# A change to a kernel

A Trainium2 kernel in Tile. Each change is traced through the code before it is run; then its result is given, and at the end why.

## The inputs

From the reference program:

~~~python
D_MODEL = 1024
BATCH = 1
SEQ = 256
DEPTH = 2
HEAD_DIM = 64
DIL_GROUPS = ((128, 1), (512, 4), (2048, 16))
DIL_HEADS_PER_GROUP = 4
DIL_HEADS = DIL_HEADS_PER_GROUP * len(DIL_GROUPS)
DIL_WIDTH = DIL_HEADS * HEAD_DIM
DIL_OUT = DIL_HEADS_PER_GROUP * HEAD_DIM
HYENA_WIDTH = 512
HYENA_ORDER = 2
HYENA_BANDS = 16
HYENA_EMB = 2 * HYENA_BANDS + 1
HYENA_HIDDEN = 64
HYENA_DECAY_MIN = -math.log(1e-2) / 1.5
HYENA_DECAY_MAX = -math.log(1e-2) / 0.3
SHORT_CONV = 3
HY_IN = (HYENA_ORDER + 1) * HYENA_WIDTH
SWA_Q_HEADS = 8
SWA_KV_HEADS = 2
SWA_RADIUS = 128
SWA_BLOCK = 128
SWA_WIDTH = SWA_Q_HEADS * HEAD_DIM
SWA_IN = (SWA_Q_HEADS + 2 * SWA_KV_HEADS) * HEAD_DIM
N_BRANCHES = 3
GATE_IN = N_BRANCHES * D_MODEL
IN_SPLITS = (3 * DIL_WIDTH, 3 * DIL_WIDTH + HY_IN, 3 * DIL_WIDTH + HY_IN + SWA_IN)
IN_WIDTH = 3 * DIL_WIDTH + HY_IN + SWA_IN + GATE_IN
ROPE_THETA = 10000.0
PEER_HEADS = 8
PEER_KEYS = 128
PEER_EXPERTS = PEER_KEYS * PEER_KEYS
PEER_QUERY = 256
~~~

The reference program's inputs, by name, type and shape:

~~~text
x: float32 [1, 256, 1024]
c: float32 [1, 1024]
w_ada: float32 [2, 1024, 6144]
b_ada: float32 [2, 6144]
w_in: float32 [2, 1024, 7680]
conv_w: float32 [2, 3, 1536]
conv_b: float32 [2, 1536]
hy_w1: float32 [2, 33, 64]
hy_b1: float32 [2, 64]
hy_w2: float32 [2, 64, 64]
hy_b2: float32 [2, 64]
hy_w3: float32 [2, 64, 2048]
hy_freq: float32 [2, 2, 64]
hy_log_decay: float32 [2, 2048]
hy_bias: float32 [2, 2, 512]
attn_sink: float32 [2, 8]
w_branch_a: float32 [2, 256, 1024]
w_branch_b: float32 [2, 512, 1024]
w_branch_c: float32 [2, 512, 1024]
w_out: float32 [2, 1024, 1024]
ln_g: float32 [2, 2, 1024]
ln_b: float32 [2, 2, 1024]
peer_wq: float32 [2, 1024, 2048]
peer_keys: float32 [2, 8, 2, 128, 128]
peer_u: float32 [2, 16384, 1024]
peer_v: float32 [2, 16384, 1024]
~~~

## The kernel

This version passes the check below. Parts that the changes do not touch are left out, as marked.

~~~python
import math
from contextlib import ExitStack
import numpy as np
import concourse.bass as bass
from concourse import mybir
F32 = mybir.dt.float32
F32R = mybir.dt.float32r
BF16 = mybir.dt.bfloat16
F16 = mybir.dt.float16
U32 = mybir.dt.uint32
AF = mybir.ActivationFunctionType
ALU = mybir.AluOpType
AX = mybir.AxisListType
PSUM = bass.MemoryType.PSUM
DEPTH = 2
ALPHA = (2 * DEPTH) ** 0.25
# ... lines 17 to 26 stand in the diff
def two_pi_parts():
    c1 = 6.28125
    c2 = float(np.float32(np.round((TWO_PI - c1) * 2.0 ** 21) / 2.0 ** 21))
    c3 = float(np.float32(TWO_PI - c1 - c2))
    return c1, c2, c3
class Stream:
    def __init__(self, nc, raw_pool, part_pool, bufs, ahead):
        self.nc, self.raw_pool, self.part_pool = nc, raw_pool, part_pool
        self.bufs, self.ahead = bufs, ahead
# ... lines 36 to 38 left out
    def add(self, key, ap, split="v"):
        self.items.append((key, ap, split))
    def _load(self):
        while self.n_load < len(self.items):
            i = self.n_load
            j = i - self.bufs
# ... lines 45 to 67 left out
        for _ in range(n):
            if self.n_split < min(self.pos + self.bufs, len(self.items)):
                self._split()
    def get(self, key, ahead=None):
        i = self.pos
        assert self.items[i][0] == key, (self.items[i][0], key)
        self.raw.pop(i - 1, None)
        self.parts.pop(i - 1, None)
        while self.n_split <= min(i + (self.ahead if ahead is None else ahead), len(self.items) - 1):
            if not self._split():
                assert self.n_split > i
                break
        self._load()
        self.pos += 1
        return self.parts[i] if self.items[i][2] else self.raw[i]
class Background:
    def __init__(self):
        self.queue = []
    def add(self, gen):
        self.queue.append(gen)
    def pump(self, n=1):
        for _ in range(n):
            while self.queue:
                try:
                    next(self.queue[0])
                    break
                except StopIteration:
                    self.queue.pop(0)
            if not self.queue:
                return
    def drain(self):
        while self.queue:
            self.pump()
class Trunk:
    def __init__(self, tc, ctx, a, out):
        self.tc, self.ctx, self.a, self.out = tc, ctx, a, out
        nc = self.nc = tc.nc
        self.const = ctx.enter_context(tc.tile_pool(name="const", bufs=1))
        self.keep = ctx.enter_context(tc.tile_pool(name="keep", bufs=1))
        self.rawp = ctx.enter_context(tc.tile_pool(name="rawp", bufs=3))
        self.hip = ctx.enter_context(tc.tile_pool(name="hip", bufs=3))
        self.wk = ctx.enter_context(tc.tile_pool(name="wk", bufs=6))
        self.sm = ctx.enter_context(tc.tile_pool(name="sm", bufs=2))
        self.pj = ctx.enter_context(tc.tile_pool(name="pj", bufs=2, space=PSUM))
        self.bgp = ctx.enter_context(tc.tile_pool(name="bgp", bufs=3, space=PSUM))
        self.op = ctx.enter_context(tc.tile_pool(name="op", bufs=1, space=PSUM))
# ... lines 114 to 126 stand in the diff
        wl = wl.rearrange("p (k n) -> p k n", k=nk)
        for kk in range(nk):
            if kk and mid:
                mid()
            k = k0 + kk
            for T in Ts:
                s = slice(T * 128, T * 128 + 128)
# ... lines 134 to 136 left out
    def feat_mm(self, ps, xh, xl, hl, mid=None):
        wh, wl = hl
        wh = wh.rearrange("p (k n) -> p k n", k=8)
        wl = wl.rearrange("p (k n) -> p k n", k=8)
        for k in range(8):
            if k == 4 and mid:
                mid()
            for j, (m, x) in enumerate(((wh, xh), (wh, xl), (wl, xh))):
                self.nc.tensor.matmul(ps, m[:, k, :], x[:, k, :],
                                      start=(k == 0 and j == 0), stop=(k == 7 and j == 2))
    def rsqrt(self, out, v, eps, tmp):
        nc = self.nc
        nc.vector.tensor_scalar(out=tmp, in0=v, scalar1=eps, scalar2=None, op0=ALU.add)
        nc.scalar.activation(out=tmp, in_=tmp, func=AF.Ln)
        nc.scalar.activation(out=out, in_=tmp, func=AF.Exp, scale=-0.5)
        nc.vector.scalar_tensor_tensor(out=tmp, in0=v, scalar=eps, in1=out, op0=ALU.add, op1=ALU.mult)
        nc.vector.tensor_tensor(out=tmp, in0=tmp, in1=out, op=ALU.mult)
        nc.vector.tensor_scalar(out=tmp, in0=tmp, scalar1=-0.5, scalar2=1.5, op0=ALU.mult, op1=ALU.add)
        nc.vector.tensor_tensor(out=out, in0=out, in1=tmp, op=ALU.mult)
    def setup(self):
        nc, a = self.nc, self.a
        c = self.const
        self.left = ExitStack()
        self.su = self.left.enter_context(self.tc.tile_pool(name="su", bufs=SU))
        self.ada_todo = [(l, j, k, h) for l in range(DEPTH) for j in range(6) for k in range(8) for h in range(2)]
        self.ada_tiles = {}
        self.ada_pos = self.ada_next = 0
        self.ada_done = None
# ... lines 165 to 189 stand in the diff
        self.ul = self.keep.tile([128, 8, 256], F32R, name="ul")
        self.adac = c.tile([128, DEPTH, 6, 8], F32, name="adac")
        self.gbc = None
    def new_x(self):
        self.xctx = ExitStack()
        self.xp = self.xctx.enter_context(self.tc.tile_pool(name="xp", bufs=1, side="right"))
        self.x = self.xp.tile([128, 2, 1024], F32, name="x")
    def plan(self):
        a, st = self.a, self.st
        n2 = (128 - N1 - NG) // 2
        for l in range(DEPTH):
            def tok(*ns):
                for n in ns:
                    for kp in range(4):
                        st.add(("tok", l, n, kp), a["wtok"][l, n, kp], "vg"[kp % 2])
            tok(0, 1, 2, 3, 4, 5)
            for n in range(12):
                st.add(("hyd", l, n), a["whyd"][l, n], "vg"[n % 2])
            tok(6, 7, 10, 11, 8, 9)
            for b in (0, 2, 1):
                for h in range(2):
                    for i in self.br_tiles(b, h):
                        st.add(("br", l, i), a["wbr"][l, i])
# ... lines 213 to 234 left out
    def ada_load(self):
        head = 32
        end = min(self.ada_pos + SU, head) if self.ada_pos < head - 1 else min(self.ada_pos + 2, len(self.ada_todo))
        while self.ada_next < end:
            i = self.ada_next
            l, j, k, h = self.ada_todo[i]
            if i < head:
                t = self.su.tile([128, 512], F32, tag="su", name="su")
            else:
                t = self.sm.tile([128, 512], F32, tag="adaw", name="adaw")
            self.ada_tiles[i] = t
            self.nc.sync.dma_start(out=t, in_=self.a["wada"][l, j, k, h])
            self.ada_next += 1
    def ada(self, until, most=1000):
        nc = self.nc
        while most:
# ... lines 251 to 254 left out
            if self.ada_pos == len(self.ada_todo) or self.ada_todo[self.ada_pos][:2] > until:
                return
            l, j, k, h = self.ada_todo[self.ada_pos]
            self.ada_load()
            w = self.ada_tiles.pop(self.ada_pos)
            self.ada_pos += 1
            most -= 1
            if k == 0 and h == 0:
                self.acc = self.sm.tile([128, 1024], F32, tag="acc", name="acc", bufs=1)
            acc = self.acc[:, h * 512:h * 512 + 512]
            if k == 0:
                nc.vector.tensor_scalar(out=acc, in0=w, scalar1=self.cond[:, 0:1], scalar2=None, op0=ALU.mult)
            else:
                nc.vector.scalar_tensor_tensor(out=acc, in0=w, scalar=self.cond[:, k:k + 1], in1=acc,
                                               op0=ALU.mult, op1=ALU.add)
            if (k, h) == (7, 1):
                self.ada_done = l, j
    def ada_column(self):
# ... lines 273 to 283 stand in the diff
        nc = self.nc
        self.gbc = self.xp.tile([128, 1024], F32, tag="gbc", name="gbc")
        for h in range(2):
            p = self.bp()
            for m in range(4):
                nc.tensor.matmul(p[:, m * 128:m * 128 + 128],
                                 self.adac[:, l, j, h * 4 + m:h * 4 + m + 1].to_broadcast([128, 128]), self.ident,
                                 start=True, stop=True)
            nc.scalar.activation(out=self.gbc[:, h * 512:h * 512 + 512], in_=p, func=AF.Copy)
    def u_columns(self, sc, sh, ln):
        nc = self.nc
        if ln is not None:
            g, b = ln
            a2 = self.sm.tile([128, 8], F32, tag="a2", name="a2")
            b2 = self.sm.tile([128, 8], F32, tag="b2", name="b2")
            nc.gpsimd.tensor_tensor(out=a2, in0=g, in1=sc, op=ALU.mult)
            nc.gpsimd.tensor_tensor(out=b2, in0=b, in1=sc, op=ALU.mult)
            nc.gpsimd.tensor_tensor(out=b2, in0=b2, in1=sh, op=ALU.add)
            sc, sh = a2, b2
        self.ucol = sc, sh
    def u_part(self, T, k, eng=None):
        nc = self.nc
        sc, sh = self.ucol
        ts = slice(T * 128, T * 128 + 128)
        p = self.bp((128, 2, 128))
        t = self.wk.tile([128, 2, 128], F32, tag="wk", name="uft")
        for i in range(2):
            nc.tensor.transpose(p[:, i, :], self.x[:, T, (k + i) * 128:(k + i) * 128 + 128], self.ident)
        for i in range(2):
            a, b = sc[:, k + i:k + i + 1], sh[:, k + i:k + i + 1]
            nc.scalar.activation(out=t[:, i, :] if eng else self.uh[:, k + i, ts], in_=p[:, i, :],
                                 func=AF.Identity, scale=a, bias=b)
# ... lines 316 to 318 left out
        if eng:
            nc.scalar.activation(out=self.uh[:, k:k + 2, ts], in_=t, func=AF.Copy)
        (eng or nc.vector).tensor_tensor(out=self.ul[:, k:k + 2, ts], in0=t,
                                         in1=self.uh[:, k:k + 2, ts].bitcast(F32), op=ALU.subtract)
    def norm_part(self, T, h, acc):
        nc = self.nc
        if h == 0:
            self.stats[T] = self.sm.tile([128, 2, 6], F32, tag="stats", name="stats")
        sl = slice(h * 512, h * 512 + 512)
        t = self.wk.tile([128, 512], F32, tag="wk", name="nt")
        nc.vector.tensor_tensor(out=t, in0=acc, in1=self.gbc[:, sl], op=ALU.mult)
        nc.vector.scalar_tensor_tensor(out=self.x[:, T, sl], in0=self.x[:, T, sl], scalar=ALPHA, in1=t,
                                       op0=ALU.mult, op1=ALU.add)
        nc.vector.bn_stats(out=self.stats[T][:, h, :], in_=self.x[:, T, sl])
    def norm_stats(self, T):
        nc = self.nc
# ... lines 335 to 342 stand in the diff
                                     op0=ALU.subtract, op1=ALU.mult)
    def ln_cols(self, l, s):
        g = self.sm.tile([128, 2, 8], F32, tag="lnc", name="lnc")
        self.load(g, self.a["lncol"][l, s])
        return g[:, 0, :], g[:, 1, :]
    def scale_x(self, l, s):
        nc = self.nc
# ... lines 350 to 355 stand in the diff
                nc.gpsimd.tensor_tensor(out=self.x[:, T, :], in0=self.x[:, T, :], in1=w, op=op)
                yield
    def filters(self, l):
        nc, a = self.nc, self.a
        fwd, F = self.fwd, self.F
        c1, c2, c3 = two_pi_parts()
        with self.tc.tile_pool(name="fil", bufs=1, side="right") as fp:
            zt = fp.tile([33, 256], F32, name="zt")
            self.load(zt, a["zt"])
            w1 = fp.tile([33, 64], F32, name="w1")
# ... lines 366 to 381 stand in the diff
                nc.tensor.matmul(p, wcur, hcur, start=True, stop=True)
                yield
                ar = fp.tile([64, 256], F32, tag="ar", name="ar")
                rd = fp.tile([64, 256], F32, tag="rd", name="rd")
# ... lines 386 to 388 left out
                nc.vector.tensor_scalar(out=rd, in0=rd, scalar1=MAGIC, scalar2=None, op0=ALU.subtract)
                for cc in (c1, c2, c3):
                    nc.vector.scalar_tensor_tensor(out=ar, in0=rd, scalar=-cc, in1=ar, op0=ALU.mult, op1=ALU.add)
                nc.vector.tensor_scalar(out=ar, in0=ar, scalar1=PI_IN, scalar2=-PI_IN, op0=ALU.min, op1=ALU.max)
                h = fp.tile([64, 256], F32, name=f"h{i}")
# ... lines 394 to 401 stand in the diff
                for n in range(4):
                    d, o = divmod(n, 2)
                    p = self.bp()
                    nc.tensor.matmul(p, hcur[:, T * 128:T * 128 + 128], w3[:, n * 512:n * 512 + 512],
                                     start=True, stop=True)
                    dec = hh[:, T, d, o, :]
                    nc.scalar.activation(out=dec, in_=ld[:, n * 512:n * 512 + 512], func=AF.Exp, scale=nt[:, T:T + 1])
# ... lines 409 to 411 left out
                    yield
            nc.vector.tensor_tensor(out=todo[1], in0=todo[0], in1=todo[1], op=ALU.mult)
            nc.vector.memset(hh[0:1, 0, 1, :, :], 0.0)
            yield
# ... lines 416 to 443 stand in the diff
                    for T in range(2):
                        nc.tensor.matmul(p, fwd[:, T, m * 128:m * 128 + 128],
                                         su[:, T, o, :] if m < 2 else hh[:, T, 1, o, :], start=(T == 0), stop=(T == 1))
                    nc.vector.tensor_tensor(out=F[:, o, m, :], in0=p, in1=nb[:, o, :], op=ALU.mult)
                    yield
                p = self.bp((1, 512))
                for T in range(2):
                    nc.tensor.matmul(p, fwd[:, T, 256:257], su[:, T, o, :], start=(T == 0), stop=(T == 1))
                nc.vector.memset(F[0:1, o, 2, :], 0.0)
                nc.scalar.activation(out=F[:, o, 4, :], in_=F[:, o, 0, :], func=AF.Copy)
                nc.vector.tensor_tensor(out=F[0:1, o, 4, :], in0=p, in1=nb[0:1, o, :], op=ALU.mult)
                yield
    def rope(self, ps, T, w):
        nc = self.nc
        n = w // 64
        src = ps[:, 0:w].rearrange("p (h s d) -> p h s d", s=2, d=32)
        cos = self.rcos[:, T, :].unsqueeze(1).to_broadcast([128, n, 32])
        sin = self.rsin[:, T, :].unsqueeze(1).to_broadcast([128, n, 32])
        t1 = self.rpp.tile([128, 512], F32, tag="r1", name="r1")[:, 0:w]
        t2 = self.wk.tile([128, w], F32, tag="wk", name="r2")
        a1 = t1.rearrange("p (h s d) -> p h s d", s=2, d=32)
        a2 = t2.rearrange("p (h s d) -> p h s d", s=2, d=32)
        cos2 = self.rcos[:, T, :].unsqueeze(1).unsqueeze(1).to_broadcast([128, n, 2, 32])
# ... lines 467 to 472 left out
    def rope_chunk(self, n, ps):
# ... lines 474 to 476 left out
        for T in range(2):
# ... lines 478 to 484 left out
        for T, r in enumerate(rs):
# ... lines 486 to 489 left out
            i0 = 0
            while i0 < w // 128:
# ... lines 492 to 505 left out
                i0 = i1
            yield
    def attention(self, l):
# ... lines 509 to 513 left out
        def scores(u):
# ... lines 515 to 541 left out
            else:
# ... lines 543 to 550 left out
                for i in range(4):
                    nc.scalar.activation(out=s[:, i, :], in_=s[:, i, :], func=AF.Exp, scale=0.125,
                                         bias=neg[:, i:i + 1], accum_out=den[:, i:i + 1])
# ... lines 554 to 601 left out
        def store():
            y, hi, lo, b, nb, qt = state.pop("out")
# ... lines 604 to 624 left out
            t = self.wk.tile([128, 256], F32, tag="wk", name="hy")
# ... lines 626 to 640 left out
    def hyena(self, l):
        nc = self.nc
        z, F, fwd, inv, Y = self.z, self.F, self.fwd, self.inv, self.Y
        for o in range(2):
# ... lines 645 to 651 left out
                t = self.wk.tile([128, 512], F32, tag="wk", name="c1")
                t2 = self.wk.tile([128, 512], F32, tag="wk", name="c2")
# ... lines 654 to 669 left out
            else:
                for c0 in range(0, 4, 2):
                    zt = self.wk.tile([128, 2, 256], F32, tag="wk", name="zt1")
# ... lines 673 to 677 left out
                    for c in range(2):
                        nc.scalar.activation(out=zt[:, c, :], in_=p[:, c, :], func=AF.Copy,
                                             scale=self.hb1[:, c0 + c:c0 + c + 1])
# ... lines 681 to 686 left out
                    nc.vector.tensor_tensor(out=zt, in0=zt, in1=self.p2T[:, c0:c0 + 2, :], op=ALU.mult)
                    nc.scalar.activation(out=self.ybh[:, c0:c0 + 2, :], in_=zt, func=AF.Copy)
                    nc.vector.tensor_tensor(out=self.ybl[:, c0:c0 + 2, :], in0=zt,
                                            in1=self.ybh[:, c0:c0 + 2, :].bitcast(F32), op=ALU.subtract)
                    yield
    def open_layer(self, l):
        nc, a = self.nc, self.a
        self.right = ExitStack()
        self.hyp = hp = self.right.enter_context(self.tc.tile_pool(name="hyp", bufs=1, side="right"))
        self.F = hp.tile([128, 2, 5, 512], F32, name="F")
        self.fwd = hp.tile([128, 2, 512], F32, name="fwd")
        self.inv = hp.tile([128, 4, 256], F32, name="inv")
        self.conv = hp.tile([128, 12, 4], F32, name="conv")
        self.hb0 = hp.tile([128, 512], F32, name="hb0")
        self.hb1 = hp.tile([128, 4], F32, name="hb1")
        self.sink = hp.tile([128, 8], F32, name="sink")
        self.rcos = hp.tile([128, 2, 32], F32, name="rcos")
        self.rsin = hp.tile([128, 2, 32], F32, name="rsin")
        gen = self.filters(l)
        next(gen)
# ... lines 707 to 712 stand in the diff
        self.load(self.conv, a["conv"][l])
        self.load(self.inv, a["inv"])
        self.load(self.hb0, a["hy_bias"][l, 0].partition_broadcast(128))
        self.load(self.hb1, a["hb1"][l])
        self.load(self.sink, a["attn_sink"][l].partition_broadcast(128))
    def first_chunk(self, l):
# ... lines 719 to 723 left out
        self.st.run()
        self.u_part(0, 0, nc.gpsimd)
        if l:
            self.norm_part(1, 0, self.vacc[1][0])
        self.st.run()
        self.u_part(0, 2, nc.gpsimd)
        tiles = [self.st.get(("tok", l, 0, kp), 2 - kp) for kp in range(3)]
        ps = self.pair()
        mm = lambda T, kp: self.tok_mm(ps, self.uh, self.ul, tiles[kp], 2 * kp, 2, 8, (T,))
        mm(0, 0)
        if l:
            self.norm_part(1, 1, self.vacc[1][1])
# ... lines 736 to 743 left out
        for kp in range(3):
            mm(1, kp)
            self.st.run()
            if kp < 2:
                self.u_part(1, 4 + 2 * kp)
        self.tok_mm(ps, self.uh, self.ul, self.st.get(("tok", l, 0, 3)), 6, 2, 8)
        return ps
    def mixer(self, l):
        nc, a, tc = self.nc, self.a, self.tc
        with ExitStack() as cx:
# ... lines 754 to 764 stand in the diff
            self.qT = ap.tile([128, 10, 256], F32, name="qT")
            self.kT = ap.tile([128, 14, 256], F32, name="kT")
            nc.gpsimd.memset(self.kT, 0.0)
            self.v = ap.tile([128, 2, 896], F32, name="v")
            self.mask = ap.tile([128, 2, 4, 256], BF16, name="mask")
            if l:
                self.bg.add(self.scale_x(l - 1, 1))
            cr = ExitStack()
            self.rpp = cr.enter_context(tc.tile_pool(name="rpp", bufs=2))
            later = Background()
            for n in range(6):
                if n:
                    ps = self.pair()
                    for kp in range(4):
                        self.tok_mm(ps, self.uh, self.ul, self.st.get(("tok", l, n, kp)), 2 * kp, 2, 8,
                                    mid=self.bg.pump)
                        self.ada((l, 4), 1)
                        self.bg.pump()
                        later.pump()
                later.drain()
                later.add(self.rope_chunk(n, ps))
                later.pump()
            later.drain()
            self.bg.drain()
# ... lines 789 to 801 left out
            def gate(b, h):
                ps = self.pair()
                for kp in range(4):
                    self.tok_mm(ps, self.uh, self.ul, self.st.get(("tok", l, 6 + 2 * b + h, kp)), 2 * kp, 2, 8,
                                mid=self.bg.pump)
                    later.drain()
# ... lines 808 to 814 left out
            for n in range(12):
                p = self.pair()[0][:, 0:256]
                self.feat_mm(p, self.uh, self.ul, self.st.get(("hyd", l, n)), mid=self.bg.pump)
                later.drain()
# ... lines 819 to 825 left out
            later.drain()
            self.bg.drain()
# ... lines 828 to 849 left out
                            t = self.wk.tile([128, 512], F32, tag="wk", name="mt")
# ... lines 851 to 857 left out
            self.bg.drain()
# ... lines 859 to 862 left out
            acc = [[None, None], [None, None]]
# ... lines 864 to 885 left out
            self.st.run()
            self.norm_part(1, 1, acc[1][1])
            self.u_part(0, 0, nc.gpsimd)
            self.u_part(0, 2, nc.gpsimd)
            self.st.run()
# ... lines 891 to 896 left out
    def merge(self, mg, ks):
        nc = self.nc
        for k in ks:
            p = self.bp((128, 2, 256))
            for kk in range(2):
                for T in range(2):
                    nc.tensor.transpose(p[:, kk, T * 128:T * 128 + 128],
                                        mg[:, T, (k + kk) * 128:(k + kk) * 128 + 128], self.ident)
            nc.scalar.activation(out=self.uh[:, k:k + 2, :], in_=p, func=AF.Copy)
            nc.vector.tensor_tensor(out=self.ul[:, k:k + 2, :], in0=p, in1=self.uh[:, k:k + 2, :].bitcast(F32),
# ... lines 907 to 919 stand in the diff
        x1 = tp.tile([128, 2, 16, 16], U32, name="x1")
        xr = tp.tile([128, 2, 16, 16, 16], F16, name="xr")
        best = tp.tile([128, 2, 8, 16], F32, name="best")
        ci = tp.tile([128, 2, 8, 16], U32, name="ci")
# ... lines 924 to 947 stand in the diff
        nc.vector.tensor_scalar(out=m, in0=ci, scalar1=64, scalar2=None, op0=ALU.is_ge)
        for w, (op, n0, n1, off) in enumerate(((ALU.logical_shift_right, 4, 2, 12.0), (ALU.bitwise_and, 15, 3, 0.0))):
            d0 = tp.tile(shape, U32, tag="d0", name="d0")
            d1 = tp.tile(shape, U32, tag="d1", name="d1")
            df = tp.tile(shape, F32, tag="df", name="df")
            nc.vector.tensor_scalar(out=d0, in0=ci, scalar1=n0, scalar2=None, op0=op)
            nc.vector.tensor_scalar(out=d1, in0=ci, scalar1=n1, scalar2=None, op0=op)
# ... lines 955 to 960 stand in the diff
        nc.scalar.activation(out=best, in_=best, func=AF.Exp)
        e12 = tp.tile([128, 2, 16, 16], F32, name="e12")
        for w in range(2):
            full = [128, 16, 16, 16]
            eq = tp.tile(full, F16, tag="eq", name="eq")
            nc.vector.tensor_tensor(out=eq, in0=k[:, w].unsqueeze(2).to_broadcast(full),
                                    in1=jt.unsqueeze(1).to_broadcast(full), op=ALU.is_equal)
            yield
            nc.vector.tensor_tensor(out=eq, in0=eq, in1=xr[:, :, w::2].rearrange("p t h j k -> p (t h) j k"),
                                    op=ALU.mult)
            yield
            for n in (8, 4, 2, 1):
                o = eq[:, :, 0:n, :] if n > 1 else e12[:, w].unsqueeze(2)
                nc.vector.tensor_tensor(out=o, in0=eq[:, :, 0:n, :], in1=eq[:, :, n:2 * n, :], op=ALU.add)
            yield
        nc.vector.tensor_reduce(out=mx, in_=best, op=ALU.add, axis=AX.X)
        nc.vector.reciprocal(out=mx, in_=mx)
        nc.vector.tensor_tensor(out=best, in0=best, in1=mx.unsqueeze(3).to_broadcast(shape), op=ALU.mult)
        for T in range(2):
            p = self.bp((128, 3, 128))
            for i, t in enumerate((e12[:, 0, T * 8:T * 8 + 8], e12[:, 1, T * 8:T * 8 + 8], best[:, T])):
                nc.tensor.transpose(p[:, i, :], t.rearrange("p h k -> p (h k)"), self.ident)
            ts = slice(T * 128, T * 128 + 128)
# ... lines 984 to 990 left out
    def peer(self, l):
        nc, a, tc = self.nc, self.a, self.tc
        last = (l, 5) if l + 1 == DEPTH else (l + 1, 1)
        with ExitStack() as cx:
            pp = cx.enter_context(tc.tile_pool(name="pp", bufs=1))
            self.sel = pp.tile([128, 4, 256, 2], F16, name="sel")
            b1 = pp.tile([128, N1, 256], F32, name="b1")
            with tc.tile_pool(name="tp", bufs=1) as tp:
                keys = tp.tile([128, 2048], F32, name="keys")
                self.load(keys, a["keys"][l])
                sc = tp.tile([128, 2, 16, 128], F32, name="sc")
                sel = self.select(sc, tp)
                self.pend = None
                def score(hp, q, sp):
                    i = hp % 4
                    for T in range(2):
                        nc.tensor.matmul(sp[T][:, i * 128:i * 128 + 128], q[:, T * 128:T * 128 + 128],
                                         keys[:, hp * 128:hp * 128 + 128], start=True, stop=True)
                    if i == 3:
                        for T in range(2):
                            nc.scalar.activation(out=sc[:, T, hp - 3:hp + 1, :].rearrange("p a b -> p (a b)"),
                                                 in_=sp[T], func=AF.Copy)
                    if hp == 3:
                        self.bg.add(sel)
                for hp in range(16):
# ... lines 1016 to 1022 stand in the diff
                        score(*self.pend)
                    self.pend = hp, q, sp
                    if hp > 3:
                        self.bg.pump()
                score(*self.pend)
                for i in range(0, N1, 2):
                    p = self.bp((128, 2, 256))
                    for h in range(2):
                        self.u_block(l, i + h, p[:, h, :])
                        self.bg.pump(2)
                    nc.scalar.activation(out=b1[:, i:i + 2, :], in_=p, func=AF.Gelu)
                self.bg.drain()
            nc.sync.dma_start(out=self.spill, in_=self.x)
            self.xctx.close()
            p2c = ExitStack()
            p2 = p2c.enter_context(tc.tile_pool(name="p2", bufs=1))
            b2 = p2.tile([128, 128 - N1, 256], F32, name="b2")
            onehot = {}
            def prepare(s):
                full = [128, 8, 64, 2]
                io = self.iota.rearrange("p (i r) -> p i r", r=2).unsqueeze(1).to_broadcast(full)
                e1, e2, gh, gl = (self.sel[:, j, 8 * s:8 * s + 8, :].unsqueeze(2).to_broadcast(full) for j in range(4))
                B, A, L = (self.wk.tile([128, 8, 128], F16, tag="wk", name="hot") for _ in range(3))
# ... lines 1046 to 1056 left out
            for s in range(NG):
# ... lines 1058 to 1065 left out
                ts = slice(8 * s, 8 * s + 8)
                nc.scalar.activation(out=b2[:, s:, ts], in_=pr[:, N1 + s:, :], func=AF.Copy, scale=1.0 / GATE_UNIT)
                for b, i0, n in ((b1, 0, N1), (b2, N1, s)):
                    if n:
                        nc.vector.scalar_tensor_tensor(out=b[:, 0:n, ts], in0=pr[:, i0:i0 + n, :],
# ... lines 1071 to 1074 left out
                p = self.bp((128, 256))
                self.u_block(l, N1 + s, p)
                n = 8 * s + 8
                nc.scalar.activation(out=p[:, 0:n], in_=p[:, 0:n], func=AF.Gelu)
                if n < 256:
                    nc.scalar.activation(out=b2[:, s, n:256], in_=p[:, n:256], func=AF.Gelu)
                late = s, p
            weigh(*late)
            self.vacc, self.vlast = [self.pair(), self.pair()], []
# ... lines 1084 to 1089 stand in the diff
                nc.scalar.activation(out=h, in_=src, func=AF.Copy)
                nc.vector.tensor_tensor(out=w, in0=src, in1=h.bitcast(F32), op=ALU.subtract)
                ready[pair] = (h, w)
            prep(0, b1[:, 0:2, :])
            for p in range(len(vseq)):
                if p < n2:
                    i = N1 + NG + 2 * p
                    ps = self.bp((128, 2, 256))
                    for h in range(2):
                        self.u_block(l, i + h, ps[:, h, :])
                    ge = self.wk.tile([128, 2, 256], F32, tag="wk", name="ge")
                    nc.scalar.activation(out=ge, in_=ps, func=AF.Gelu)
                    nc.vector.tensor_tensor(out=ge, in0=ge, in1=b2[:, i - N1:i - N1 + 2, :], op=ALU.mult)
                    prep(i // 2, ge)
                elif p + 1 < len(vseq):
                    v = vseq[p + 1]
                    prep(v, b1[:, 2 * v:2 * v + 2, :] if 2 * v < N1 else b2[:, 2 * v - N1:2 * v - N1 + 2, :])
                ph, pl = ready.pop(vseq[p])
                for j in range(2):
                    n = 2 * p + j
                    left = 2 * len(vseq) - 1 - n
                    vh, vl = self.st.get(("v", l, 2 * vseq[p] + j), left if left < 3 else None)
                    if left < 3:
                        self.vlast.append((ph[:, j], pl[:, j], vh, vl))
                    else:
# ... lines 1115 to 1131 stand in the diff
            s = slice(T * 128, T * 128 + 128)
            for h in hs:
                w = slice(h * 512, h * 512 + 512)
                for c, (x, v) in enumerate(((ph, vh), (pl, vh), (ph, vl))):
                    self.nc.tensor.matmul(self.vacc[T][h], x[:, s], v[:, w], start=start and c == 0,
                                          stop=stop and c == 2)
    def end_experts(self):
        for T in range(2):
            for h in range(2):
                for i, t in enumerate(self.vlast):
                    self.v_mm(*t, (T,), (h,), False, i == len(self.vlast) - 1)
                if T == 0:
                    self.norm_part(T, h, self.vacc[T][h])
    def finish(self):
        nc = self.nc
        l = DEPTH - 1
        with self.tc.tile_pool(name="fin", bufs=1) as fp:
            g, b = (fp.tile([128, 1024], F32, name=n) for n in "gb")
            self.load(g, self.a["ln"][l, 1, 0].partition_broadcast(128))
# ... lines 1151 to 1167 stand in the diff
        self.plan()
        for l in range(DEPTH):
            self.mixer(l)
            self.peer(l)
        self.finish()
# ... lines 1173 to 1177 left out
def constants():
    f32 = np.float32
    S, HD = 256, 64
# ... lines 1181 to 1184 left out
    idx = np.arange(S, dtype=f32)
    t = (idx / f32(S - 1)).astype(f32)
    w = (f32(2.0 * math.pi) * idx / f32(S)).astype(f32)
# ... lines 1188 to 1261 left out
~~~

## The check

Each version is built for the chip and then run in the instruction-level simulator with its race detector on. The run must end, and the outputs must be finite and agree with the reference within bounds. A version can fail by a data race, a semaphore race, a deadlock, NaN or inf, wrong values, a read of memory that it has not written, or a refusal by the build. The simulator fills memory that was never written with NaN and refuses most reads of bytes that still belong to an earlier tile. Tile gives a tile its slot at its first write; tiles of one tag take their slots in the order in which the code first writes them, while other ready work may be reordered; a deadlock over slots is found when the kernel is built.

## Change 1, to the kernel above

~~~diff
--- before.py
+++ after.py
@@ -17,10 +17,11 @@
 LN_EPS = 1e-5
 NEG = -1e30
 LOWEST = -3.0e38
-N1 = 24
+N1 = 28
 NG = 32
 GATE_UNIT = 32768.0
 SU = 20
+RSQRT_GUESS = float(0x5F3759DF)
 TWO_PI = 2.0 * math.pi
 PI_IN = 3.1415925
 MAGIC = 12582912.0
@@ -114,13 +115,14 @@
         self.st = Stream(nc, self.rawp, self.hip, 3, 2)
         self.bg = Background()
         self.stats = {}
+        self.loader = nc.scalar
     def pair(self):
         t = self.pj.tile([128, 2, 512], F32, tag="pj", name="pj")
         return [t[:, 0, :], t[:, 1, :]]
     def bp(self, shape=(128, 512)):
         return self.bgp.tile(list(shape), F32, tag="bg", name="bg")
     def load(self, t, ap):
-        self.nc.scalar.dma_start(out=t, in_=ap)
+        self.loader.dma_start(out=t, in_=ap)
     def tok_mm(self, psums, xh, xl, hl, k0, nk, K, Ts=(0, 1), mid=None):
         wh, wl = hl
         wh = wh.rearrange("p (k n) -> p k n", k=nk)
@@ -165,25 +167,19 @@
         cc = c.tile([128, 8], F32, name="cc")
         self.load(cc, a["c"])
         self.new_x()
+        self.ada_load()
         self.open_layer(0)
-        self.ada_load()
-        self.ident = c.tile([128, 128], F32, name="ident")
-        self.load(self.ident, a["ident"])
-        self.bcol = c.tile([128, DEPTH, 6, 8], F32, name="bcol")
-        self.load(self.bcol, a["bada"])
-        self.load(self.x, a["x"].rearrange("(T p) d -> p T d", p=128))
-        it = self.wk.tile([128, 128], F32, tag="wk", name="iota32")
-        self.load(it, a["iota"])
         self.cond = c.tile([128, 8], F32, name="cond")
         e = c.tile([128, 8], F32, name="ce")
         nc.scalar.activation(out=e, in_=cc, func=AF.Exp, scale=-1.0)
         nc.vector.tensor_scalar(out=e, in0=e, scalar1=1.0, scalar2=None, op0=ALU.add)
         nc.vector.reciprocal(out=e, in_=e)
         nc.vector.tensor_tensor(out=self.cond, in0=cc, in1=e, op=ALU.mult)
-        self.iota = c.tile([128, 128], F16, name="iota")
-        nc.scalar.activation(out=self.iota, in_=it, func=AF.Copy)
-        self.ones = c.tile([128, 1], F32, name="ones")
-        nc.vector.memset(self.ones, 1.0)
+        self.ident = c.tile([128, 128], F32, name="ident")
+        self.load(self.ident, a["ident"])
+        self.bcol = c.tile([128, DEPTH, 6, 8], F32, name="bcol")
+        self.load(self.bcol, a["bada"])
+        self.load(self.x, a["x"].rearrange("(T p) d -> p T d", p=128))
         dp = self.ctx.enter_context(self.tc.tile_pool(name="dp", bufs=1, space=bass.MemoryType.DRAM))
         self.spill = dp.tile([128, 2, 1024], F32, name="spill")
         self.uh = self.keep.tile([128, 8, 256], F32R, name="uh")
@@ -273,11 +269,13 @@
         nc = self.nc
         l, j = self.ada_done
         self.ada_done = None
-        p = self.bp((128, 8))
-        for m in range(8):
-            nc.tensor.matmul(p[:, m:m + 1], self.acc[:, m * 128:m * 128 + 128], self.ones, start=True, stop=True)
         t = self.adac[:, l, j, :]
-        nc.vector.tensor_tensor(out=t, in0=p, in1=self.bcol[:, l, j, :], op=ALU.add)
+        for h in range(2):
+            p = self.bp((128, 4, 128))
+            for m in range(4):
+                nc.tensor.transpose(p[:, m, :], self.acc[:, (h * 4 + m) * 128:(h * 4 + m) * 128 + 128], self.ident)
+            nc.vector.tensor_reduce(out=t[:, h * 4:h * 4 + 4], in_=p, op=ALU.add, axis=AX.X)
+        nc.vector.tensor_tensor(out=t, in0=t, in1=self.bcol[:, l, j, :], op=ALU.add)
         if j in (1, 4):
             nc.vector.tensor_scalar(out=t, in0=t, scalar1=1.0, scalar2=None, op0=ALU.add)
     def gate_row(self, l, j):
@@ -335,8 +333,18 @@
         m = self.sm.tile([128, 2], F32, tag="mv", name="mv")
         nc.vector.bn_aggr(out=m, in_=self.stats[T])
         r = self.sm.tile([128, 2], F32, tag="rs", name="rs")
-        self.rsqrt(r[:, 0:1], m[:, 1:2], LN_EPS, r[:, 1:2])
-        return m[:, 0:1], r[:, 0:1]
+        v, t = m[:, 1:2], self.sm.tile([128, 1], F32, tag="rt", name="rt")
+        y = r[:, 0:1]
+        nc.vector.tensor_scalar(out=v, in0=v, scalar1=LN_EPS, scalar2=None, op0=ALU.add)
+        nc.vector.tensor_scalar(out=t.bitcast(U32), in0=v.bitcast(U32), scalar1=1, scalar2=None,
+                                op0=ALU.logical_shift_right)
+        nc.vector.tensor_scalar(out=y.bitcast(U32), in0=t.bitcast(U32), scalar1=-1.0, scalar2=RSQRT_GUESS,
+                                op0=ALU.mult, op1=ALU.add)
+        for _ in range(4):
+            nc.vector.tensor_tensor(out=t, in0=y, in1=y, op=ALU.mult)
+            nc.vector.scalar_tensor_tensor(out=t, in0=t, scalar=-0.5, in1=v, op0=ALU.mult, op1=ALU.mult)
+            nc.vector.scalar_tensor_tensor(out=y, in0=t, scalar=1.5, in1=y, op0=ALU.add, op1=ALU.mult)
+        return m[:, 0:1], y
     def norm_end(self, T):
         m, r = self.norm_stats(T)
         self.nc.vector.tensor_scalar(out=self.x[:, T, :], in0=self.x[:, T, :], scalar1=m, scalar2=r,
@@ -350,6 +358,7 @@
         for i, op in enumerate((ALU.mult, ALU.add)):
             w = self.xp.tile([128, 1024], F32, tag="gbc", name="lnrow")
             nc.gpsimd.dma_start(out=w, in_=self.a["ln"][l, s, i].partition_broadcast(128))
+            yield
             yield
             yield
             for T in range(2):
@@ -366,16 +375,16 @@
             self.load(w1, a["hy_w1"][l])
             w2 = fp.tile([64, 64], F32, name="w2")
             self.load(w2, a["hy_w2"][l])
-            w3 = fp.tile([64, 2048], F32, name="w3")
-            self.load(w3, a["hy_w3"][l])
             col = fp.tile([64, 4], F32, name="col")
             self.load(col, a["hycol"][l])
             nt = fp.tile([128, 2], F32, name="nt")
             self.load(nt, a["negt"])
+            yield
+            w3 = fp.tile([64, 2048], F32, name="w3")
+            self.load(w3, a["hy_w3"][l])
             ld = fp.tile([128, 2048], F32, name="ld")
             self.load(ld, a["log_decay"][l].partition_broadcast(128))
             yield
-            nc.scalar.activation(out=ld, in_=ld, func=AF.Exp)
             hcur, wcur = zt, w1
             for i in range(2):
                 p = self.bp((64, 256))
@@ -394,8 +403,10 @@
                 nc.scalar.activation(out=h, in_=ar, func=AF.Sin)
                 yield
                 hcur, wcur = h, w2
+            nc.scalar.activation(out=ld, in_=ld, func=AF.Exp)
             ones = fp.tile([128, 128], F32, name="ones128")
             nc.vector.memset(ones, 1.0)
+            yield
             hh = fp.tile([128, 2, 2, 2, 512], F32, name="hh")
             todo = None
             for T in range(2):
@@ -416,28 +427,27 @@
             nb = fp.tile([128, 2, 512], F32, name="nb")
             def square(i):
                 o, T, d = i // 4, i // 2 % 2, i % 2
-                sq = fp.tile([128, 512], F32, tag="sq", name="sq", bufs=2)
+                sq = fp.tile([128, 512], F32, tag="sq", name="sq", bufs=3)
                 nc.scalar.activation(out=sq, in_=hh[:, T, d, o, :], func=AF.Square)
                 return sq
-            def add_parts(T, o):
-                nc.gpsimd.tensor_tensor(out=su[:, T, o, :], in0=hh[:, T, 0, o, :], in1=hh[:, T, 1, o, :], op=ALU.add)
-                nc.gpsimd.tensor_tensor(out=hh[:, T, 1, o, :], in0=hh[:, T, 0, o, :], in1=hh[:, T, 1, o, :],
-                                        op=ALU.subtract)
             su = ld.rearrange("p (t o n) -> p t o n", t=2, o=2)
-            norms = [self.bp(), self.bp()]
-            sq = square(0)
-            yield
-            for i in range(8):
-                o = i // 4
-                nxt = square(i + 1) if i < 7 else None
-                nc.tensor.matmul(norms[o], ones, sq, start=(i % 4 == 0), stop=(i % 4 == 3))
-                sq = nxt
-                if i % 2:
-                    add_parts(i // 2 % 2, o)
+            for o in range(2):
+                sq = square(4 * o)
                 yield
-                if i % 4 == 3:
-                    self.rsqrt(nb[:, o, :], norms[o], 1e-12, fp.tile([128, 512], F32, tag="rt", name="rt"))
-            yield
+                for i in range(1, 4):
+                    nxt = square(4 * o + i)
+                    yield
+                    nc.vector.tensor_tensor(out=sq, in0=sq, in1=nxt, op=ALU.add)
+                for T in range(2):
+                    h0, h1 = hh[:, T, 0, o, :], hh[:, T, 1, o, :]
+                    nc.gpsimd.tensor_tensor(out=su[:, T, o, :], in0=h0, in1=h1, op=ALU.add)
+                    nc.gpsimd.tensor_tensor(out=h1, in0=h0, in1=h1, op=ALU.subtract)
+                yield
+                p = self.bp()
+                nc.tensor.matmul(p, ones, sq, start=True, stop=True)
+                yield
+                self.rsqrt(nb[:, o, :], p, 1e-12, fp.tile([128, 512], F32, tag="rt", name="rt"))
+                yield
             for o in range(2):
                 for m in range(4):
                     p = self.bp()
@@ -707,6 +717,11 @@
         self.bg.add(gen)
     def layer_loads(self, l):
         a = self.a
+        if l == 0:
+            it = self.wk.tile([128, 128], F32, tag="wk", name="iota32")
+            self.load(it, a["iota"])
+            self.iota = self.const.tile([128, 128], F16, name="iota")
+            self.nc.gpsimd.tensor_copy(self.iota, it)
         self.load(self.fwd, a["fwd"])
         self.load(self.rcos, a["rcos"])
         self.load(self.rsin, a["rsin"])
@@ -754,11 +769,11 @@
             if l == 0:
                 while self.ada_pos < 32:
                     self.ada((0, 1), 2)
-                    if self.ada_pos == 8:
-                        self.layer_loads(0)
-                    self.bg.pump()
+                    if self.ada_pos % 4 == 0:
+                        self.bg.pump()
                 self.ada((0, 1))
                 self.left.close()
+                self.layer_loads(0)
             ps = self.first_chunk(l)
             ca = ExitStack()
             ap = ca.enter_context(tc.tile_pool(name="attp", bufs=1))
@@ -907,13 +922,18 @@
                                     op=ALU.subtract)
     def u_block(self, l, i, p):
         self.feat_mm(p, self.uh, self.ul, self.st.get(("u", l, i)))
-    def top16(self, vals, idx, src):
-        nc = self.nc
-        nc.vector.max(out=vals[:, 0:8], in_=src)
-        nc.vector.max_index(out=idx[:, 0:8], in_max=vals[:, 0:8], in_values=src)
-        nc.vector.match_replace(out=src, in_to_replace=vals[:, 0:8], in_values=src, imm_value=LOWEST)
-        nc.vector.max(out=vals[:, 8:16], in_=src)
-        nc.vector.max_index(out=idx[:, 8:16], in_max=vals[:, 8:16], in_values=src)
+    def top16(self, *args):
+        nc = self.nc
+        for v, i, s in args:
+            nc.vector.max(out=v[:, 0:8], in_=s)
+        for v, i, s in args:
+            nc.vector.max_index(out=i[:, 0:8], in_max=v[:, 0:8], in_values=s)
+        for v, i, s in args:
+            nc.vector.match_replace(out=s, in_to_replace=v[:, 0:8], in_values=s, imm_value=LOWEST)
+        for v, i, s in args:
+            nc.vector.max(out=v[:, 8:16], in_=s)
+        for v, i, s in args:
+            nc.vector.max_index(out=i[:, 8:16], in_max=v[:, 8:16], in_values=s)
     def select(self, sc, tp):
         nc = self.nc
         v1 = tp.tile([128, 2, 16, 16], F32, name="v1")
@@ -924,24 +944,29 @@
         jt = tp.tile([128, 16, 16], F16, name="jt")
         mx = tp.tile([128, 2, 8], F32, name="gmx")
         nc.scalar.activation(out=jt, in_=self.iota[:, 0:16].unsqueeze(2).to_broadcast([128, 16, 16]), func=AF.Copy)
+        def spread(g, T):
+            nc.scalar.activation(out=xr[:, T, 4 * g:4 * g + 4].rearrange("p h j k -> p (h j) k"),
+                                 in_=x1[:, T, 4 * g:4 * g + 4, :].rearrange("p h j -> p (h j)").unsqueeze(2)
+                                 .to_broadcast([128, 64, 16]), func=AF.Copy)
         for g in range(4):
             for hp in range(4 * g, 4 * g + 4):
+                self.top16(*((v1[:, T, hp, :], x1[:, T, hp, :], sc[:, T, hp, :]) for T in range(2)))
+                yield
+                if g and hp % 4 == 1:
+                    spread(g - 1, 0)
+                    spread(g - 1, 1)
+            cand = [tp.tile([128, 2, 112], F32, tag="cand", name="cand", bufs=2) for T in range(2)]
+            for c0, i0, ni, nj in ((0, 0, 4, 16), (64, 4, 12, 4)):
                 for T in range(2):
-                    self.top16(v1[:, T, hp, :], x1[:, T, hp, :], sc[:, T, hp, :])
-                    yield
-            for T in range(2):
-                nc.scalar.activation(out=xr[:, T, 4 * g:4 * g + 4].rearrange("p h j k -> p (h j) k"),
-                                     in_=x1[:, T, 4 * g:4 * g + 4, :].rearrange("p h j -> p (h j)").unsqueeze(2)
-                                     .to_broadcast([128, 64, 16]), func=AF.Copy)
-                cand = tp.tile([128, 2, 112], F32, tag="cand", name="cand", bufs=2)
-                a, b = v1[:, T, 4 * g:4 * g + 4:2, :], v1[:, T, 4 * g + 1:4 * g + 4:2, :]
-                for c0, i0, ni, nj in ((0, 0, 4, 16), (64, 4, 12, 4)):
-                    nc.vector.tensor_tensor(out=cand[:, :, c0:c0 + ni * nj].rearrange("p h (i j) -> p h i j", i=ni),
+                    a, b = v1[:, T, 4 * g:4 * g + 4:2, :], v1[:, T, 4 * g + 1:4 * g + 4:2, :]
+                    nc.vector.tensor_tensor(out=cand[T][:, :, c0:c0 + ni * nj]
+                                            .rearrange("p h (i j) -> p h i j", i=ni),
                                             in0=a[:, :, i0:i0 + ni].unsqueeze(3).to_broadcast([128, 2, ni, nj]),
                                             in1=b[:, :, 0:nj].unsqueeze(2).to_broadcast([128, 2, ni, nj]), op=ALU.add)
-                for i in range(2):
-                    self.top16(best[:, T, 2 * g + i, :], ci[:, T, 2 * g + i, :], cand[:, i, :])
-                    yield
+            for i in range(2):
+                h = 2 * g + i
+                self.top16(*((best[:, T, h, :], ci[:, T, h, :], cand[T][:, i, :]) for T in range(2)))
+                yield
         shape = [128, 2, 8, 16]
         m = tp.tile(shape, F32, name="late")
         k = tp.tile([128, 2, 16, 16], F16, name="k12")
@@ -955,6 +980,7 @@
             nc.vector.scalar_tensor_tensor(out=df, in0=d1, scalar=off, in1=d0, op0=ALU.subtract, op1=ALU.subtract)
             nc.vector.tensor_tensor(out=df, in0=df, in1=m, op=ALU.mult)
             nc.vector.tensor_tensor(out=k[:, w].rearrange("p (t h) k -> p t h k", t=2), in0=df, in1=d0, op=ALU.add)
+            spread(3, w)
             yield
         nc.vector.tensor_copy(mx, best[:, :, :, 0])
         nc.vector.tensor_tensor(out=best, in0=best, in1=mx.unsqueeze(3).to_broadcast(shape), op=ALU.subtract)
@@ -1016,7 +1042,7 @@
                     if hp % 4 == 0:
                         sp = self.pair()
                     p = self.bp((128, 256))
-                    self.feat_mm(p, self.uh, self.ul, self.st.get(("wq", l, hp)), mid=self.bg.pump)
+                    self.feat_mm(p, self.uh, self.ul, self.st.get(("wq", l, hp)))
                     q = self.wk.tile([128, 256], F32, tag="wk", name="q")
                     nc.scalar.activation(out=q, in_=p, func=AF.Copy)
                     if self.pend:
@@ -1084,6 +1110,7 @@
             n2 = (128 - N1 - NG) // 2
             vseq = self.vseq()
             ready = {}
+            scale = Background()
             def prep(pair, src):
                 h = self.wk.tile([128, 2, 256], F32R, tag="wk", name="Ph")
                 w = self.wk.tile([128, 2, 256], F32R, tag="wk", name="Pl")
@@ -1115,17 +1142,20 @@
                         self.v_mm(ph[:, j], pl[:, j], vh, vl, range(2), range(2), n == 0, False)
                         self.ada(last, 1)
                         self.bg.pump()
+                        scale.pump()
                 if vseq[p] == (N1 + NG) // 2 - 1:
                     p2c.close()
                     self.new_x()
-                    nc.sync.dma_start(out=self.x, in_=self.spill)
-                    self.bg.add(self.scale_x(l, 0))
+                    self.loader = nc.gpsimd
+                    self.load(self.x, self.spill)
+                    scale.add(self.scale_x(l, 0))
                     if l + 1 < DEPTH:
                         self.lnc = self.ln_cols(l, 1)
                         self.open_layer(l + 1)
                         self.layer_loads(l + 1)
+                    self.loader = nc.scalar
             self.ada(last)
-            self.bg.drain()
+            scale.drain()
             self.gate_row(l, 5)
     def v_mm(self, ph, pl, vh, vl, Ts, hs, start, stop):
         for T in Ts:
@@ -1151,17 +1181,23 @@
             self.load(b, self.a["ln"][l, 1, 1].partition_broadcast(128))
             self.end_experts()
             out = self.out.rearrange("(T p) d -> p T d", p=128)
-            for T in range(2):
-                if T:
-                    for h in range(2):
-                        self.norm_part(T, h, self.vacc[T][h])
-                m, r = self.norm_stats(T)
-                for h in range(2):
-                    s = slice(h * 512, h * 512 + 512)
-                    x = self.x[:, T, s]
-                    nc.vector.scalar_tensor_tensor(out=x, in0=x, scalar=m, in1=g[:, s], op0=ALU.subtract, op1=ALU.mult)
-                    nc.vector.scalar_tensor_tensor(out=x, in0=x, scalar=r, in1=b[:, s], op0=ALU.mult, op1=ALU.add)
-                    nc.sync.dma_start(out=out[:, T, s], in_=x)
+            m, r = self.norm_stats(0)
+            x = self.x[:, 0, :]
+            mr = fp.tile([128, 1], F32, name="mr")
+            nc.vector.scalar_tensor_tensor(out=mr, in0=m, scalar=-1.0, in1=r, op0=ALU.mult, op1=ALU.mult)
+            nc.scalar.activation(out=x, in_=x, func=AF.Identity, scale=r, bias=mr)
+            nc.gpsimd.tensor_tensor(out=x, in0=x, in1=g, op=ALU.mult)
+            nc.gpsimd.tensor_tensor(out=x, in0=x, in1=b, op=ALU.add)
+            nc.scalar.dma_start(out=out[:, 0, :], in_=x)
+            for h in range(2):
+                self.norm_part(1, h, self.vacc[1][h])
+            m, r = self.norm_stats(1)
+            for h in range(2):
+                s = slice(h * 512, h * 512 + 512)
+                x = self.x[:, 1, s]
+                nc.vector.scalar_tensor_tensor(out=x, in0=x, scalar=m, in1=g[:, s], op0=ALU.subtract, op1=ALU.mult)
+                nc.vector.scalar_tensor_tensor(out=x, in0=x, scalar=r, in1=b[:, s], op0=ALU.mult, op1=ALU.add)
+                nc.sync.dma_start(out=out[:, 1, s], in_=x)
         self.xctx.close()
     def run(self):
         self.setup()
~~~

### Trace

1. The hunks in order.
   - N1 goes from 24 to 28; RSQRT_GUESS is added.
   - `loader` chooses the DMA queue.
   - `setup` is reordered; `self.ones` and the early iota go.
   - `ada_column` uses transposes plus a reduce, in tag "bg".
   - `norm_stats` uses bit-trick rsqrt, tag "rt" in `sm`.
   - `scale_x` gets one more yield.
   - `filters`: w3/ld load one step later, the Exp of `ld` moves, norms are summed on VectorE, "sq" has bufs=3.
   - `layer_loads` builds iota and moves behind `left.close()`.
   - `top16` interleaves two T; `select` is reordered; the `mid` pump in the wq loop goes.
   - `peer` gets a second Background, `scale`, and reloads through gpsimd.
   - `finish` splits T=0 off.

2. N1 = 28. `b1` is 28 KiB and `b2` is 100 KiB, still 128 KiB together. In the `tp` phase `b1` grows by 4 KiB. The `tp` tiles come to about 64 KiB (sc 16, xr 16, keys 8, eq 8, small ones), so tp + b1 + sel + x + gbc is about 108 KiB, below the 132 KiB that b1 + b2 + sel take later. Pairs: N1+NG = 60, so n2 = 34, and for p = 0 `i` is 60 (pair 30), for p = 33 it is 126 (pair 63). The closing test is `vseq[p] == 29`. Pair 13 covers 26, 27 (below N1, b1); pair 14 starts at 28, giving `b2[:, 0:2]`. The body of `vseq` is left out; `plan` forms n2 from the same names.

3. `setup`. Does anything read before its write? `ada_load` needs `su`, `ada_todo` and `ada_tiles`, all set above it. `open_layer(0)` only makes tiles and runs `next(gen)`, which loads. `ident` and `bcol` are loaded before any `ada_column`. `self.ones` was read at the removed matmul; no other printed line reads it, since `filters` has its own `ones`.

4. `ada_column`. p is [128,4,128] fp32, 2048 bytes, one bank. Four transposes write disjoint 128-column parts. p[n, m, k] = acc[k, block m, n], and the reduce over X sums k, which is the sum over partitions that the ones matmul gave. h = 0 writes t[:, 0:4], h = 1 writes t[:, 4:8]; then bcol is added. Each p is consumed at once. VectorE reads one PSUM tensor, which is legal.

5. `norm_stats`. `v` gets eps. For v = 1: 0x3F800000 >> 1 = 0x1FC00000, and GUESS minus that is 0x3F7759DF, about 0.966. The Trainium skill's page on VectorE scalar operands and raw bits says bit operations are exact and arithmetic is fp32, so the subtraction may round by some 64 units in the last place. Does that matter? It is only the starting guess. Newton: t = y², t = -0.5·t·v, y = (t+1.5)·y, four times, which converges from a few percent to fp32 level. The value near 1e9 is positive and fits U32. The mean in m[:, 0:1] is untouched.

6. `filters`, order of first writes. `next` stops after `negt`. Pump 1 loads w3 and ld. w3 is first read in the n loop and ld by the Exp, both later. The Exp stands before the decay activation that reads ld. Layer 0: pumps come only where `ada_pos` is a multiple of 4 up to 32, so at most eight. Could those reach the matmul reading `fwd`, whose load is now after the loop? Needed first: loads (1), two sine rounds (at least 4), ones (1), eight (T, n) steps, then the norm yields. Eight pumps would end near the first decay step; lines 251 to 254 are left out, but a few extra pumps would still be far short.

7. The norm loop. For o = 0: square(0), then 1, 2, 3 are added into `sq`. i = 1 is T=0,d=1; i = 3 is T=1,d=1. The subtract into h1 is traced after all four squares, so the squares see unmodified hh. Three slots hold sq and the successive nxt. `su` aliases ld, whose last Exp read is traced earlier. One ones-matmul gives the sum over partitions on every row. `p` is held across one yield; formerly two norm banks were held across many. With three "bg" slots, a caller's p and a self-freeing p of `ada_column` still fit.

8. `layer_loads(0)`. `it` is written by DMA, then gpsimd copies SBUF fp32 to fp16; GpSimd touches no PSUM here. `iota` is first read in `select`, long after. `fwd`, `rcos`, `rsin` are loaded before `first_chunk`. Allocating from `const` while later pools are open is legal in the same manner as the `cond` tile made after `su` opens; the tile comes from its own open pool.

9. `select` against `score`. Can a pump trace a read of `sc` before its write? score(3) runs in iteration hp=4 and adds `sel`. Pump 1 at hp=4 takes sc hp 0; pumps 2 to 4 take 1 to 3; pumps 5, 6 (hp=8, 9) do group 0 candidates; pump 7 (hp=10) takes hp 4, written by score(7) in iteration 8. Pumps 8 to 10 take 5 to 7, and 11, 12 (hp=14, 15) the candidates of group 1. Group 2 needs score(11), iteration 12. Group 3 needs score(15), run before the N1 loop pumps. Every write precedes.

10. `top16` and `spread`. For each tuple the order max, max_index, match_replace, max, max_index is kept. Vals, idx and src of T=0 and T=1 are disjoint. `spread(g-1, ·)` comes at hp%4==1 for g = 1, 2, 3, covering groups 0 to 2; `spread(3, 0)` and `spread(3, 1)` come with w = 0, 1, before `eq` reads xr. The two cand tiles per g take both slots and are released by their own last reads before the next g.

11. `peer`, the end. `scale.drain()` replaces `bg.drain()`, so filters of layer 1 may survive into the mixer. Could `gbc` be mixed? `scale_x(l, 0)` finishes before `gate_row(l, 5)` takes the slot; `scale_x(l-1, 1)` is added after `first_chunk`. The `fil` pool is on the right above `hyp` and is closed by the mixer's `self.bg.drain()` after the six chunks, before attention and hyena read anything. Layer 0 already runs filters beside `attp` and `rpp`. The x reload on gpsimd reads the tracked DRAM tile `spill`, fp32 to fp32; the Trainium skill's DMA page requires the completion wait, and Tile inserts it. The lines of the mixer near 754 are left out.

12. `finish`. mr = -m·r; Identity gives x·r - m·r = (x-m)·r, then g and b are applied on gpsimd, all SBUF. T=1 uses the second slots of mv, rs, rt. vacc[1] matmuls ended in `end_experts`.

13. The riskiest new access is the filter matmul on `fwd` after the moved load, closed by the yield count in step 6; next is the undrained generator, closed by the mixer's drain. No fault was found, so the forecast is that the version passes, with some doubt left for omitted lines.

Verdict before the run: it passes the check (chance of passing: 82 in 100).

### Result

The version passed the check.

## Why change 1 passed

A near version read memory that it had not written, or went out of bounds:

~~~text
RuntimeError: Attempt to read data for sbuf tensor sc_3414 (id: 560) accessed memory that's potentially conflicting with
  - s_2230 (line 527, 
~~~

From that version to this one:

~~~diff
--- before.py
+++ after.py
@@ -1043,5 +1043,5 @@
                         sp = self.pair()
                     p = self.bp((128, 256))
-                    self.feat_mm(p, self.uh, self.ul, self.st.get(("wq", l, hp)), mid=self.bg.pump)
+                    self.feat_mm(p, self.uh, self.ul, self.st.get(("wq", l, hp)))
                     q = self.wk.tile([128, 256], F32, tag="wk", name="q")
                     nc.scalar.activation(out=q, in_=p, func=AF.Copy)
~~~

The easiest place to break was the first read of `sc` for a score group that had not been written. `score` copies four `hp` slices into `sc` only at `if i == 3:`, and `score(*self.pend)` runs one iteration late, so `score(7)` runs in iteration 8. The new `select` yields 6 times per group: four paired `top16` calls, then two on `cand`. Pump 7 therefore reads `sc` for hp 4.

The passing version pumps once per iteration, at `if hp > 3:`, from hp=4, so pump 7 falls at hp=10. Pump 12 falls at hp=15, and group 2 starts only at pump 13, after the final `score`.

The near version also passes `mid=self.bg.pump`, which fires at `k == 4`. `sel` is added in iteration 4 after that point, so the pumps run 1 at hp=4, 2 and 3 at hp=5, 4 and 5 at hp=6, 6 and 7 at hp=7. Pump 7 then reads `sc` hp 4 one iteration before its write, in bytes that the message ties to `s_2230`, likely attention's `s`. The old `select` gave 12 yields per group, so the doubled pump was safe there.

The deciding rule is program order in the code; the message shows the checker refusing the early read.

On a chip. No chip run of this version is shown, and a pass in the simulator leaves that open.

The trace in hindsight. The forecast was right, and step 9 decided it: pump 7 at hp=10, `score(7)` in iteration 8, group 3 after the last `score`. These counts hold. Step 9 does not say that the removed `mid` pump makes them so; the near run does.

Step 11 is false in "The lines of the mixer near 754 are left out": they stand in the diff, from `if l == 0:` to the attention pool. Step 13 is false in "The riskiest new access is the filter matmul on `fwd`": the near run shows the read of `sc`, which one extra pump per iteration breaks.

Steps 2 and 6 rested partly on left-out lines: the body of `vseq` and part of `ada`. The pass settles the doubts over `fwd` and the undrained generator for this run in the simulator.

To carry over. When a generator is made to do more work per yield, recount its pumps against the statement that writes each tile it reads, including pumps passed as `mid` callbacks and the iteration by which the write lags.
